# One transformer block with mixed attention, memory attention and a 32-expert layer

A Trainium2 kernel in raw Bass, and a series of changes to it. Each change is traced through the code, then its result is given.

The kernel takes 256 tokens of width 1024 through three kinds of attention heads, a memory attention and a layer of 32 experts, with each engine running its own program. Up to the expert layer TensorE keeps its transposes in PSUM banks 0 to 3 and its products, apart from the discarded ones of `keep_busy`, in banks 4 to 7, and each bank is reused after a semaphore count shows that its earlier content has been taken out. In the expert layer 64 tokens at a time are gathered, multiplied by weights that the sync queue streams through a ring of ten slots, and scattered back into `X`. Before the first scatter, `give_biases` multiplies the transposed gates by the experts' output biases into the scatter banks, and VectorE adds the product to `X`. Many SBUF tiles share the bytes of one scratch region, so the semaphores also order the reuse of that memory.

## The inputs

The reference program's inputs, by name, type and shape:

~~~text
x: float32 [1, 256, 1024]
mem: float32 [1, 256, 1024]
positions: int32 [1, 256]
g_mix: float32 [1, 1024]
w_in: float32 [1, 1024, 2596]
b_forget: float32 [1, 4]
g_qa: float32 [1, 64]
g_ka: float32 [1, 64]
g_cq: float32 [1, 384]
g_ckv: float32 [1, 256]
w_uq: float32 [1, 384, 576]
w_ukv: float32 [1, 256, 768]
g_qb: float32 [1, 96]
g_kb: float32 [1, 96]
g_qc: float32 [1, 64]
g_kc: float32 [1, 64]
g_group: float32 [1, 1024]
w_out: float32 [1, 1024, 1024]
g_xmem: float32 [1, 1024]
g_mem: float32 [1, 1024]
w_mq: float32 [1, 1024, 256]
w_mkv: float32 [1, 1024, 512]
g_qm: float32 [1, 64]
g_km: float32 [1, 64]
w_mo: float32 [1, 256, 1024]
g_ffn: float32 [1, 1024]
w_router: float32 [1, 1024, 32]
b_router: float32 [1, 32]
w_e1: float32 [1, 32, 1024, 2048]
b_e1: float32 [1, 32, 2048]
w_e2: float32 [1, 32, 1024, 1024]
b_e2: float32 [1, 32, 1024]
~~~

## The kernel

This version passes the check below. Parts that the changes do not touch are left out, as marked.

~~~python
import itertools
import math
import numpy as np
import concourse.bass as bass
from concourse import mybir
F32 = mybir.dt.float32
I32 = mybir.dt.int32
ALU = mybir.AluOpType
ACT = mybir.ActivationFunctionType
AX = mybir.AxisListType
P = 128
D = 1024
T = 256
NT = T // P
KC = D // P
HD = 64
FOX_H, MLA_H, DIL_H, MEM_H = 4, 6, 6, 4
Q_RANK, KV_RANK = 384, 256
NOPE, ROPE = 64, 32
QK = NOPE + ROPE
ROT = HD // 4
THETA = 500000.0
EPS = 1e-6
BIG = 1e30
E = 32
F = 1024
SLOTS = 64
MAX_ROUNDS = T // SLOTS
STEPS = E * MAX_ROUNDS
ALPHA, LIMIT = 1.702, 7.0
WIDTHS = [("qa", 256), ("ka", 256), ("va", 256), ("fa", 4), ("cq", Q_RANK), ("ckv", KV_RANK),
          ("kr", ROPE), ("qc", 384), ("kc", 384), ("vc", 384)]
COL = {}
# ... lines 34 to 37 left out
IN_W = _at
CHUNKS = {"cq": ("cq", "cq", 65536), "ckv": ("ckv", "kr", 77824), "qk": ("qa", "ka", 0), "vf": ("va", "fa", 16384),
          "qc": ("qc", "qc", 24704), "kc": ("kc", "kc", 36992), "vc": ("vc", "vc", 49280)}
CHUNKS = {n: (COL[a][0], COL[b][1], at) for n, (a, b, at) in CHUNKS.items()}
UNIT_NAMES = [f"{k}{h}" for k, n in (("f", FOX_H), ("m", MLA_H), ("d", DIL_H)) for h in range(n)]
U_OF = {n: u for u, n in enumerate(UNIT_NAMES)}
W1_ROWS, W2_ROWS = 2, 4
W1_UNITS, W2_UNITS = KC // W1_ROWS, F // P // W2_ROWS
UNIT = 2 * F * W1_ROWS
RING = 10
GROUP = 5
PER_STEP = W1_UNITS + W2_UNITS
MORE = (0, 35, 30, 35)
AT_TURN, AT_SCATTER, AT_GATHER, AT_GATHER_TURN, AT_HIDDEN = 1, (3, 5), 4, 6, 1
B_W1, B_W2, B_SCAT, B_GATHER, B_HID = 0, 2, 3, 5, 6
def build(nc, x, mem, positions, g_mix, w_in, b_forget, g_qa, g_ka, g_cq, g_ckv, w_uq, w_ukv,
          g_qb, g_kb, g_qc, g_kc, g_group, w_out, g_xmem, g_mem, w_mq, w_mkv, g_qm, g_km,
          w_mo, g_ffn, w_router, b_router, w_e1, b_e1, w_e2, b_e2, out):
    base = 16512
    def at(name, shape, off, dt=F32):
        return nc.alloc_sbuf_tensor_at(name, shape, dt, offset=base + off)
    ring = [at(f"ring{k}", [P, UNIT], 16384 * a) for k, a in enumerate((0, 1, 2, 3, 6, 7, 8, 9, 4, 5))]
    win = {n: at(f"w_in_{n}", [P, KC, b - a], o) for n, (a, b, o) in CHUNKS.items()}
# ... lines 61 to 90 left out
    Z = 163840
    X = at("x_sb", [P, NT, D], Z)
    H = at("h_sb", [P, NT, D], Z + 8192)
# ... lines 94 to 102 left out
    more_i, more_groups = more[:, 0:1], more[:, 1:2]
    ident = at("ident", [P, P], Z + 23744)
    U = at("upper", [P, 3, P], Z + 24256)
    stat = at("stat", [P, 448], Z + 25792)
# ... lines 107 to 111 left out
    SG = {}
# ... lines 113 to 118 left out
        SG[n_] = late_smalls[:, small_at:small_at + w_] if small_at < 160 else smalls[:, small_at - 160:small_at - 160 + w_]
        small_at += w_
    O = Z + 29824
    hT = at("h_T", [P, KC, T], O)
    SCR = at("scratch", [P, 2560], O + 8192)
    Sb, Pb, PTb = (SCR[:, 768 * k:768 * k + 768].rearrange("p (b n) -> p b n", b=2) for k in range(3))
    Pm = at("mem_probs", [P, NT, 4 * T], O + 8192)
    junk_x1 = Pm[:, 1, :]
    rt = at("route", [P, 8, NT, 36], O + 8192)
    gate_twice = at("gate_twice", [P, NT, 3 * E], O + 10496)
    Hs = at("hidden", [P, F], O)
    xgT = at("xg_T", [P, KC // 2, 2, SLOTS], O + 4096)
    xg = at("xg_rows", [P, D // 2], O + 6144)
    glu = at("glu", [P, KC // 2, 2, SLOTS], O + 8192)
    lin = at("lin", [P, KC // 2, 2, SLOTS], O + 10240)
    sig = at("sig", [P, KC // 2, 2, SLOTS], O + 12288)
    actT = at("act_T", [P, KC // 2, 2, SLOTS], O + 14336)
    Ys = at("y_sb", [P, D // 2], O + 16384)
    b2s = at("b2_sb", [P, D // 2], O + 16384)
    rt_gateT = at("gate_T", [P, T], Z + 24256)
    PS = nc.alloc_psum_tensor("banks", [P, 8, 512], F32)
    sems = {}
    def S(name):
        if name not in sems:
            sems[name] = nc.alloc_semaphore(name)
        return sems[name]
    V, G, A, TE = nc.vector, nc.gpsimd, nc.scalar, nc.tensor
    REQ = {"x": 2, "latents": 4, "fox": 16, "mla": 24, "mem": 2, "dil": 24, "mem_k": 8, "groups": 4, "group_d": 2,
           "x1_0": 1, "x1_1": 1, "x2_0": 1, "x2_1": 1}
    NREQ = sum(REQ.values())
    REQ_AT = dict(zip(REQ, itertools.accumulate(REQ.values(), initial=0)))
    REQ_NO = {n: k for k, n in enumerate(REQ)}
    def cols_of(kind, name):
        a = kind * NREQ + REQ_AT[name]
        return stat[:, a:a + REQ[name]]
# ... lines 154 to 175 left out
    ATT = list(units())
# ... lines 177 to 182 left out
    def row_cols(q):
        a = P * W1_ROWS * (q // W1_ROWS) + q % W1_ROWS
        return slice(a, a + W1_ROWS * (P - 1) + 1, W1_ROWS)
    def hidden_cols(q, par):
        a = 2 * (P * W2_ROWS * (q // W2_ROWS) + q % W2_ROWS) + par
        return slice(a, a + 2 * W2_ROWS * (P - 1) + 1, 2 * W2_ROWS)
    class Banks:
        def __init__(self, first):
            self.first, self.n = first, 0
        def next(self):
            self.n += 1
            return PS[:, self.first + (self.n - 1) % 4, :]
    made, turned_no, left_no = {}, {}, {}
    def bank_of(name):
        return PS[:, 4 + (made[name] - 1) % 4, :]
    def heads(ap, h):
        return ap.rearrange("p t (h d) -> p t h d", h=h)
# ... lines 200 to 202 left out
    def _(pe):
        product, turn = Banks(4), Banks(0)
        held = [None] * 4
        def into(name, release=None):
            bank = product.next()
            made[name] = product.n
            slot = (product.n - 1) % 4
            for sem, count in held[slot] or ():
                pe.wait_ge(S(sem), count)
            if release is None:
                left_no[name] = len(left_no) + 1
                release = [("mm_out", left_no[name])]
            held[slot] = release
            return bank
        def turn_blocks(name, blocks, rows=P):
            bank = turn.next()
            turned_no[name] = turn.n
            if turn.n > 4:
                pe.wait_ge(S("turned_out"), turn.n - 4)
            for k, src in enumerate(blocks):
                ins = TE.transpose(bank[0:rows, P * k:P * k + P], src, ident[:])
            ins.then_inc(S("turned"), 1)
        def keep_busy(n):
            pe.wait_ge(S("turned_out"), turn.n - 3)
            for _ in range(n):
                TE.matmul(PS[:, turn.n % 4, 0:P], ident[:], ident[:], start=True, stop=True)
        def turn_rows(name, src, t):
            for half in range(2):
                turn_blocks(f"{name}{t}{half}", [src[:, t, P * c:P * c + P] for c in range(4 * half, 4 * half + 4)])
# ... lines 232 to 237 left out
        def rows(t):
            return lambda c: hT[:, c, t * P:(t + 1) * P]
# ... lines 240 to 243 left out
        def score(name):
            u = U_OF[name]
            q, k = ATT[u][0:2]
            cols = 384
            bank = into("score_" + name)
            TE.matmul(bank[:, 0:cols - 256], q[:, 0:P], k[:, 0:cols - 256], start=True, stop=True)
            TE.matmul(bank[:, cols - 256:cols], q[:, P:2 * P], k[:, 0:256], start=True,
                      stop=True).then_inc(S("mm_done"), 1)
        def turn_p(name):
            u = U_OF[name]
            cols = 384
            pe.wait_ge(S("exped"), u + 1)
            turn_blocks("p_" + name, [Pb[:, u % 2, a:a + P] for a in range(0, cols, P)])
# ... lines 257 to 267 left out
        def memory(name, t, a):
            multiply(f"{name}{t}", rows(t), lambda c: wmkv[:, c, a:a + 256], KC)
        def merge(name, t, half, chunks):
            multiply(f"{name}{t}{half}", lambda c: hT[:, chunks[c], t * P:(t + 1) * P],
                     lambda c: wout[:, chunks[c], 512 * half:512 * half + 512], len(chunks))
# ... lines 273 to 309 left out
        TE.matmul(bank[:, 4:8], U[:, 2, :], logf[:, 0, :], start=True, stop=False)
        TE.matmul(bank[:, 4:8], U[:, 0, :], logf[:, 1, :], start=False, stop=True).then_inc(S("mm_done"), 1)
        for h in range(FOX_H):
            bank = into(f"bias{h}")
            TE.matmul(bank[:, 0:P], logfb[:, 0, h, :], U[:, 0, :], start=True, stop=True)
            TE.matmul(bank[:, P:2 * P], logfb[:, 0, h, :], U[:, 2, :], start=True, stop=False)
            TE.matmul(bank[:, P:2 * P], logfb[:, 1, h, :], U[:, 0, :], start=False,
                      stop=True).then_inc(S("mm_done"), 1)
        pe.wait_ge(S("turned_out"), turned_no["fox1"])
        score("f0")
# ... lines 320 to 372 left out
            turn_blocks(f"dil{w}b", [proj[:, t, q0 + 384 * w + 2 * P:q0 + 384 * w + 3 * P] for t in range(NT)])
        value("m5")
        pe.wait_ge(S("turned_out"), turned_no["dil1b"])
        score("d0")
        score("d1")
        memory("mem_v", 1, 256)
        turn_p("d0")
        score("d2")
        turn_p("d1")
        keep_busy(7)
        pe.wait_ge(S("groups_normed"), 1)
        for t in range(NT):
            turn_blocks(f"h{t}a", [H[:, t, P * c:P * c + P] for c in range(4)])
            turn_blocks(f"h{t}b", [H[:, t, 4 * P:5 * P]])
        value("d0")
        value("d1")
        pe.wait_ge(S("w_out_in"), 16)
        pe.wait_ge(S("turned_out"), turned_no["h1b"])
        merge("wo", 0, 0, range(5))
# ... lines 392 to 407 left out
        for k in range(8):
            ins = TE.transpose(bank[:, 64 * k:64 * k + 64], b1s[:, hidden_cols(k // 2, k % 2)], ident[0:64, 0:64])
        ins.then_inc(S("turned"), 1)
        turn_p("d5")
# ... lines 412 to 417 left out
        def out_d(t, half):
            pe.wait_ge(S("turned_out"), turned_no[f"hd{t}"])
            merge("wd", t, half, range(5, KC))
        def turn_x_half(name, added_name, t, half):
            pe.wait_ge(S("mm_out"), left_no[f"{added_name}{t}{half}"])
            turn_blocks(f"{name}{t}{half}", [X[:, t, P * c:P * c + P] for c in range(4 * half, 4 * half + 4)])
        def turn_x(name, added_name, t):
            for half in range(2):
                turn_x_half(name, added_name, t, half)
        def queries(t):
            bank = into(f"q{t}", [("q_left", t + 1)])
            for j in range(2):
                for c in range(KC):
                    if j == 0 and c % 4 == 0:
                        pe.wait_ge(S("turned_out"), turned_no[f"x1_{t}{c // 4}"])
                    ins = TE.matmul(bank[:, P * j:P * j + P], wmq[:, c, P * j:P * j + P], hT[:, c, t * P:(t + 1) * P],
                                    start=(c == 0), stop=(c == KC - 1))
            ins.then_inc(S("mm_done"), 1)
        def query_sums(t):
            pe.wait_ge(S("q_squared"), t + 1)
            bank = into(f"ss{t}")
            for j in range(2):
                ins = TE.matmul(bank[:, j:4:2], qsq[:, j, t * P:(t + 1) * P], halves, start=True, stop=True)
            ins.then_inc(S("mm_done"), 1)
        def mem_scores(t):
            pe.wait_ge(S("q_left"), t + 1)
            banks = [into(f"s{par}{t}", [("mem_exped", 4 * t + 2 * par + 2)]) for par in range(2)]
            for j in range(2):
                for par in range(2):
                    r = 64 * par
                    ins = TE.matmul(banks[par][:, T * j:T * j + T], qmT[r:r + 64, j, t * P:(t + 1) * P],
                                    memT[r:r + 64, j, :], start=True, stop=True)
                    if j == 1:
                        ins.then_inc(S("mm_done"), 1)
        def turn_probs(t):
            for par in range(2):
                pe.wait_ge(S("probs_normed"), 2 * t + par + 1)
                turn_blocks(f"pm{t}{par}", [Pm[:, t, 512 * par + P * k:512 * par + P * k + P] for k in range(4)])
        def mem_values(t):
            pe.wait_ge(S("turned_out"), turned_no[f"pm{t}1"])
            bank = into(f"o{t}", [("o_left", t + 1)])
            for j in range(2):
                for c in range(2):
                    for par in range(2):
                        a = 256 + 64 * (2 * j + par)
                        b = 512 * par + 256 * j + P * c
                        ins = TE.matmul(bank[64 * par:64 * par + 64, P * j:P * j + P], KVm[:, c, a:a + 64],
                                        H[:, t, b:b + P], start=(c == 0), stop=(c == 1))
            ins.then_inc(S("mm_done"), 1)
        def mem_out(t):
            pe.wait_ge(S("o_left"), t + 1)
            for half in range(2):
                multiply(f"mo{t}{half}", lambda c: omT[:, c, t * P:(t + 1) * P],
                         lambda c: wmo[:, c, 512 * half:512 * half + 512], 2)
        def route(t, half):
            if half == 0:
                into(f"router{t}")
            pe.wait_ge(S("turned_out"), turned_no[f"x2_{t}{half}"])
            for c in range(4 * half, 4 * half + 4):
                ins = TE.matmul(bank_of(f"router{t}")[:, 0:E], hT[:, c, t * P:(t + 1) * P], router_w[:, c, :],
                                start=(c == 0), stop=(c == KC - 1))
            if half == 1:
                ins.then_inc(S("mm_done"), 1)
        out_d(0, 0)
        out_d(0, 1)
        out_d(1, 0)
        turn_x("x1_", "wd", 0)
        out_d(1, 1)
        pe.wait_ge(S("w_mq_scaled"), 1)
        queries(0)
        turn_x("x1_", "wd", 1)
        query_sums(0)
        mem_scores(0)
        queries(1)
        keep_busy(5)
        turn_probs(0)
        query_sums(1)
        mem_scores(1)
        pe.wait_ge(S("w_mo_in"), 16)
        mem_values(0)
        mem_out(0)
        turn_probs(1)
        keep_busy(2)
        mem_values(1)
        turn_x("x2_", "mo", 0)
        mem_out(1)
        pe.wait_ge(S("router_scaled"), 1)
        turn_x_half("x2_", "mo", 1, 0)
        route(0, 0)
        turn_x_half("x2_", "mo", 1, 1)
        route(0, 1)
        route(1, 0)
        route(1, 1)
        mask = rt[:, 5]
        keep_busy(5)
        bank = into("ranks")
        pe.wait_ge(S("mask_ready"), 1)
        TE.matmul(bank[:, 0:E], U[:, 1, :], mask[:, 0, 0:E], start=True, stop=True)
        TE.matmul(bank[:, E:2 * E], U[:, 2, :], mask[:, 0, 0:E], start=True, stop=False)
        pe.wait_ge(S("mask_ready"), 2)
        TE.matmul(bank[:, E:2 * E], U[:, 1, :], mask[:, 1, 0:E], start=False, stop=True).then_inc(S("mm_done"), 1)
        bank = into("count", [("counted", 1)])
        assert product.n % 4 == 1
        TE.matmul(bank[:, 0:E], U[:, 2, :], mask[:, 0, 0:E], start=True, stop=False)
        TE.matmul(bank[:, 0:E], U[:, 2, :], mask[:, 1, 0:E], start=False, stop=True).then_inc(S("mm_done"), 1)
        def turn_gates():
            pe.wait_ge(S("gates_doubled"), 1)
            for t in range(NT):
                ins = TE.transpose(PS[0:3 * E, B_HID, P * t:P * t + P], gate_twice[:, t, :], ident[:])
            ins.then_inc(S("gates_turned"), 1)
        def gather(i):
            pe.wait_ge(S("hot_made"), i + 1)
            if not (isinstance(i, int) and i == 0):
                pe.wait_ge(S("xgT_out"), i)
            for t in range(NT):
                for h in range(2):
                    ins = TE.matmul(PS[SLOTS * h:SLOTS * h + SLOTS, B_GATHER, :], hot[:, t, :],
                                    H[:, t, 512 * h:512 * h + 512], start=(t == 0), stop=(t == NT - 1))
            ins.then_inc(S("gathered"), 1)
        def turn_gathered(i):
            pe.wait_ge(S("xg_out"), i + 1)
            for q in range(KC // 2):
                ins = TE.transpose(PS[:, B_GATHER, P * q:P * q + P], xg[:, row_cols(q)], ident[:])
            ins.then_inc(S("xg_turned"), 1)
        def turn_hot(i):
            pe.wait_ge(S("added"), NT * (i + 1))
            pe.wait_ge(S("hotg_made"), i + 1)
            for t in range(NT):
                ins = TE.transpose(PS[:, B_SCAT, t * P:(t + 1) * P], hotg[:, t, :], ident[:])
            ins.then_inc(S("hot_turned"), 1)
        def scatter(i, t, first=B_SCAT):
            pe.wait_ge(S("hotT_out"), i + 1)
            pe.wait_ge(S("y_out"), i + 1)
            if t and first == B_SCAT:
                pe.wait_ge(S("added"), NT * (i + 1) + t)
            for h in range(2):
                a = SLOTS * h
                ins = TE.matmul(PS[:, first + h, :], hotT[a:a + SLOTS, t * P:(t + 1) * P], Ys[a:a + SLOTS, :],
                                start=True, stop=True)
            ins.then_inc(S("scattered"), 1)
        def give_biases(t):
            if t:
                pe.wait_ge(S("added"), t)
            else:
                pe.wait_ge(S("gateT_out"), 1)
                pe.wait_ge(S("b2_in"), 32)
                pe.wait_ge(S("counted"), 1)
            for b in range(2):
                r = slice(64 * b, 64 * b + E)
                ins = TE.matmul(PS[:, B_SCAT + b, :], rt_gateT[r, t * P:(t + 1) * P], b2s[r, :], start=True, stop=True)
            ins.then_inc(S("scattered"), 1)
        def multiply_w1(i, units, c):
            u, j = c // W1_ROWS, c % W1_ROWS
            slot, loads = units(u)
            if j == 0:
                pe.wait_ge(S(f"landed{slot}"), 16 * loads)
            if c == 0:
                pe.wait_ge(S("xgT_out"), i + 1)
                if not (isinstance(i, int) and i == 0):
                    pe.wait_ge(S("hidden_out"), i)
            left = xgT[:, c % 4, c // 4, :]
            for b in range(2):
                for h in range(2):
                    ins = TE.matmul(PS[SLOTS * h:SLOTS * h + SLOTS, B_W1 + b, :], left,
                                    ring[slot][:, 2 * F * j + F * h + 512 * b:2 * F * j + F * h + 512 * b + 512],
                                    start=(c == 0), stop=(c == KC - 1))
            if j == W1_ROWS - 1:
                ins.then_inc(S("w1_used"), 1)
        def multiply_w2(i, units, pair, last=False):
            for c in (2 * pair, 2 * pair + 1):
                k, j = c // W2_ROWS, c % W2_ROWS
                slot, loads = units(k)
                if j == 0:
                    pe.wait_ge(S(f"landed{slot}"), 16 * loads)
                elif last and j == 2:
                    pe.wait_ge(S(f"rest_landed{k}"), 16)
                if c == 0:
                    pe.wait_ge(S("act_ready"), i + 1)
                    if not (isinstance(i, int) and i == 0):
                        pe.wait_ge(S("y_out"), i)
                for h in range(2):
                    ins = TE.matmul(PS[SLOTS * h:SLOTS * h + SLOTS, B_W2, :], actT[:, c % 4, c // 4, :],
                                    ring[slot][:, D * j + 512 * h:D * j + 512 * h + 512],
                                    start=(c == 0), stop=(c == KC - 1))
                if j == W2_ROWS - 1:
                    ins.then_inc(S("w2_used"), 1)
        def turn_hidden(i):
            pe.wait_ge(S("hidden_out"), i + 1)
            if not (isinstance(i, int) and i == 0):
                pe.wait_ge(S("lin_summed"), i)
            for par in range(2):
                for q in range(KC // 2):
                    ins = TE.transpose(PS[:, B_HID + par, P * q:P * q + P],
                                       Hs[:, hidden_cols(q, par)], ident[:])
            ins.then_inc(S("hidden_turned"), 1)
        def first(n):
            return lambda k: (n + k, 1)
        def of_group(g, n):
            return lambda k: ((n + k) % RING, 3 * g + ((n + k) // RING + 2))
        def step(g, q):
            i = GROUP * g + (2 + q)
            w1, w2 = of_group(g, PER_STEP * q), of_group(g, PER_STEP * q + W1_UNITS)
            for c in range(KC):
                multiply_w1(i, w1, c)
                if c == AT_TURN:
                    turn_hot(i - 2)
                if c in AT_SCATTER:
                    scatter(i - 2, AT_SCATTER.index(c))
                if c == AT_GATHER:
                    gather(i + 1)
                if c == AT_GATHER_TURN:
                    turn_gathered(i + 1)
            for k in range(KC // 2):
                multiply_w2(i - 1, w2, k)
                if k == AT_HIDDEN:
                    turn_hidden(i)
        pe.wait_ge(S("turned_out"), turn.n)
        pe.wait_ge(S("mm_out"), len(left_no))
        pe.wait_ge(S("rows_gained"), NT)
        gather(0)
        keep_busy(2)
        turn_gathered(0)
        turn_gates()
        for c in range(KC):
            multiply_w1(0, first(0), c)
            if c == AT_GATHER:
                gather(1)
            if c == AT_GATHER_TURN:
                turn_gathered(1)
        give_biases(0)
        for c in range(KC):
            multiply_w1(1, first(4), c)
            if c == 1:
                pe.wait_ge(S("more_known"), 1)
                turn_hidden(0)
            if c == AT_GATHER:
                gather(2)
            if c == AT_GATHER_TURN:
                turn_gathered(2)
        for k in range(KC // 2):
            multiply_w2(0, first(8), k)
            if k == 0:
                give_biases(1)
            if k == AT_HIDDEN:
                turn_hidden(1)
        groups = pe.value_load(more_groups[0:1, 0:1], min_val=0, max_val=sum(MORE) // GROUP) + (E - 2) // GROUP
        nn = GROUP * groups + 2
        with pe.Fori(0, groups) as g:
            for q in range(GROUP):
                step(g, q)
        last_units = of_group(groups, 0)
        turn_hot(nn - 2)
        multiply_w2(nn - 1, last_units, 0, last=True)
        scatter(nn - 2, 0)
        multiply_w2(nn - 1, last_units, 1, last=True)
        scatter(nn - 2, 1)
        multiply_w2(nn - 1, last_units, 2, last=True)
        turn_hot(nn - 1)
        multiply_w2(nn - 1, last_units, 3, last=True)
        scatter(nn - 1, 0)
        scatter(nn - 1, 1, B_W1)
    @blk.sync
    def _(sp):
        for t in range(NT):
            sp.dma_start(X[:, t, :], x[0, t * P:(t + 1) * P, :]).then_inc(S(f"x{t}_in"), 16)
        w_in_v = w_in[0].rearrange("(c p) n -> p c n", p=P)
        def load_w_in(n):
            a, b, _ = CHUNKS[n]
            sp.dma_start(win[n][:], w_in_v[:, :, a:b]).then_inc(S(f"w_in_{n}_in"), 16)
# ... lines 687 to 701 left out
        def load_w1(e, u, slot):
            sp.dma_start(ring[slot][:], w1_v[e, u]).then_inc(S(f"landed{slot}"), 16)
        def load_w2(e, k, slot):
            sp.dma_start(ring[slot][:], w2_v[e, k]).then_inc(S(f"landed{slot}"), 16)
# ... lines 706 to 718 left out
        sp.wait_ge(S("mm_done"), made["value_d5"])
        for u in range(2):
            load_w1(1, u, 4 + u)
        for k in range(W2_UNITS):
            load_w2(0, k, 8 + k)
        sp.wait_ge(S("mm_done"), made["wd11"])
        for u in (1, 2):
            load_w1(0, u, u)
        sp.wait_ge(S("turned"), turned_no["pm11"])
        for h in range(2):
            sp.dma_start(b2s[64 * h:64 * h + E, :], b_e2[0, :, 512 * h:512 * h + 512]).then_inc(S("b2_in"), 16)
        sp.wait_ge(S("mm_done"), made["mo11"])
        load_w1(1, 2, 6)
        sp.wait_ge(S("squared"), REQ_NO["x2_1"] + 1)
        sp.wait_ge(S("rows_gained"), NT)
        load_w1(1, 3, 7)
        def wait_used(g, n):
            i = GROUP * g + (2 + n // PER_STEP)
            r = n % PER_STEP
            if r < W1_UNITS:
                sp.wait_ge(S("w1_used"), W1_UNITS * i + (r + 1))
            else:
                sp.wait_ge(S("w2_used"), W2_UNITS * i + (r - W1_UNITS + 1 - W2_UNITS))
        def load_group(g, first=False):
            for n in range(PER_STEP * GROUP):
                if first and n < RING:
                    if n < 2 * W1_UNITS:
                        sp.wait_ge(S("w1_used"), n + 1)
# ... lines 747 to 754 left out
                if r < W1_UNITS:
                    load_w1(i % E if first else bass.ds(i % E, 1), r, slot)
                else:
                    load_w2((i - 1) % E if first else bass.ds((i - 1) % E, 1), r - W1_UNITS, slot)
        load_group(0, first=True)
        sp.wait_ge(S("more_known"), 1)
        groups = sp.value_load(more_groups[0:1, 0:1], min_val=0, max_val=sum(MORE) // GROUP) + (E - 2) // GROUP
        with sp.Fori(1, groups) as g:
            load_group(g)
        for k in range(W2_UNITS):
            wait_used(groups - 1, PER_STEP * GROUP - RING + k)
            sp.dma_start(ring[k][:, 0:2 * D], w2_v[E - 1, k, :, 0:2 * D]).then_inc(S(f"landed{k}"), 16)
            sp.dma_start(ring[k][:, 2 * D:], w2_v[E - 1, k, :, 2 * D:]).then_inc(S(f"rest_landed{k}"), 16)
        for k in range(2 * NT):
            t, a = k // 2, slice(512 * (k % 2), 512 * (k % 2) + 512)
            sp.wait_ge(S("half_done"), k + 1)
            sp.dma_start(out[0, t * P:(t + 1) * P, a], X[:, t, a]).then_inc(S("stored"), 16)
        sp.wait_ge(S("stored"), 32 * NT)
    @blk.gpsimd
    def _(pool):
        n = [0]
        def link(ins):
            n[0] += 1
            ins.then_inc(S("pool_chain"), 1)
            pool.wait_ge(S("pool_chain"), n[0])
        inv = rope[:, 7, 0, :]
        for i in range(16):
# ... lines 782 to 787 left out
        G.iota(mtmp_i[:, 0, P:3 * P], pattern=[[-1, 2 * P]], base=1024 + P, channel_multiplier=1)
        link(G.memset(ident[:], 0.0))
        G.affine_select(out=ident[:], in_=ident[:], pattern=[[-1, P]], compare_op=ALU.not_equal, fill=1.0,
                        base=0, channel_multiplier=1)
        G.affine_select(out=NBs[:, 0, 0:P], in_=NBs[:, 0, 0:P], pattern=[[-1, P]], compare_op=ALU.is_ge,
# ... lines 793 to 813 left out
        for w in (1, 0):
            if w == 0:
                pool.wait_ge(S("mla_q_normed"), 1)
            for t in range(NT):
# ... lines 818 to 822 left out
                if (w, t) == (0, 1):
                    last.then_inc(S("mla_rotated"), 1)
                else:
                    link(last)
# ... lines 827 to 829 left out
        for t in range(NT):
# ... lines 831 to 837 left out
            if t == 1:
                last.then_inc(S("dil_rotated"), 1)
            else:
                link(last)
# ... lines 842 to 858 left out
        def hot_for_gather(i):
# ... lines 860 to 865 left out
            ins.then_inc(S("hot_made"), 1)
        def hot_for_scatter(i, first=False):
            if not first:
                pool.wait_ge(S("hot_turned"), i)
# ... lines 870 to 886 left out
    def _(act):
# ... lines 888 to 890 left out
        act.dma_start(pos_i[:], positions[0].rearrange("(t p) -> p t", p=P),
                      allow_slow_non_contiguous=True).then_inc(S("pos_in"), 16)
        act.dma_start(gain0[:], g_mem[0].partition_broadcast(P)).then_inc(S("g_mem_in"), 16)
        def leave(name, out_ap, k, cols, rows=P):
# ... lines 895 to 949 left out
        for k, g in ((0, g_xmem), (1, g_ffn)):
            act.dma_start(gcol[:, k, :], g[0].rearrange("(c p) -> p c", p=P),
                          allow_slow_non_contiguous=True).then_inc(S("g_columns_in"), 16)
        act.wait_ge(S("mla_ready"), 1)
        act.wait_ge(S("squares_read"), 1)
# ... lines 955 to 1043 left out
        def probs_leave(t):
            for par in range(2):
                leave(f"pm{t}{par}", H[:, t, 512 * par:512 * par + 512], None, 512)
        def square_row(name, t, last, junk_row):
            act.wait_ge(S("mm_out"), left_no[last])
            square(name, [(junk_row, X[:, t, :], cols_of(0, name))])
        act.wait_ge(S("mm_done"), made["wd01"])
# ... lines 1051 to 1056 left out
        def o_leaves(t):
            act.wait_ge(S("mm_done"), made[f"o{t}"])
            A.copy(omT[:, :, t * P:(t + 1) * P],
                   bank_of(f"o{t}")[:, 0:2 * P].rearrange("p (j n) -> p j n", j=2)).then_inc(S("o_left"), 1)
        mem_exps(0)
# ... lines 1062 to 1075 left out
            if half == 1:
                ins.then_inc(S("squared"), 1)
            leave(f"x2_1{half}", hT[:, 4 * half:4 * half + 4, P:2 * P], 4, 512)
        act.wait_ge(S("logits_ready"), 1)
        for t in range(NT):
            ins = A.activation(rt[:, 4, t, 0:E], rt[:, 0, t, 0:E], ACT.Exp, bias=rt[:, 2, t, 0:1])
        ins.then_inc(S("gates_exped"), 1)
        def gates_leave():
            act.wait_ge(S("gates_turned"), 1)
            A.copy(rt_gateT[0:3 * E, :], PS[0:3 * E, B_HID, 0:T]).then_inc(S("gateT_out"), 1)
        def xg_leaves(i):
            act.wait_ge(S("gathered"), i + 1)
            if not (isinstance(i, int) and i == 0):
                act.wait_ge(S("xg_turned"), i)
            A.copy(xg[:], PS[:, B_GATHER, :]).then_inc(S("xg_out"), 1)
        def xgT_leaves(i):
            act.wait_ge(S("xg_turned"), i + 1)
            if not (isinstance(i, int) and i == 0):
                act.wait_ge(S("w1_used"), W1_UNITS * i)
            A.copy(xgT[:].rearrange("p q h s -> p (q h s)"), PS[:, B_GATHER, :]).then_inc(S("xgT_out"), 1)
        def hidden_leaves(i):
            act.wait_ge(S("w1_used"), W1_UNITS * (i + 1))
            if not (isinstance(i, int) and i == 0):
                act.wait_ge(S("hidden_turned"), i)
            A.copy(Hs[:], PS[:, B_W1:B_W1 + 2, :].rearrange("p b n -> p (b n)")).then_inc(S("hidden_out"), 1)
        def gate_leaves(i):
            act.wait_ge(S("glu_ready"), i + 1)
            if not (isinstance(i, int) and i == 0):
                act.wait_ge(S("act_ready"), i)
            A.activation(sig[:], glu[:], ACT.Sigmoid, scale=ALPHA).then_inc(S("sig_ready"), 1)
        def y_leaves(i):
            act.wait_ge(S("w2_used"), W2_UNITS * (i + 1))
            act.wait_ge(S("scattered"), NT * (i + 1))
            A.copy(Ys[:], PS[:, B_W2, :]).then_inc(S("y_out"), 1)
        def hot_leaves(i):
            act.wait_ge(S("hot_turned"), i + 1)
            A.copy(hotT[:], PS[:, B_SCAT, 0:T]).then_inc(S("hotT_out"), 1)
        xg_leaves(0)
        xgT_leaves(0)
# ... lines 1115 to 1121 left out
        xgT_leaves(2)
        nn = act.value_load(more_i[0:1, 0:1], min_val=0, max_val=sum(MORE)) + E
        with act.Fori(2, nn) as i:
            y_leaves(i - 2)
            gate_leaves(i - 1)
            hot_leaves(i - 2)
            xg_leaves(i + 1)
            hidden_leaves(i)
            xgT_leaves(i + 1)
        gate_leaves(nn - 1)
        y_leaves(nn - 2)
        hot_leaves(nn - 2)
        hot_leaves(nn - 1)
        y_leaves(nn - 1)
    @blk.vector
    def _(dve):
        product = Banks(4)
        chain = [0]
        req = [0]
        left = [0]
        def link(ins):
            chain[0] += 1
            ins.then_inc(S("dve_chain"), 1)
            dve.wait_ge(S("dve_chain"), chain[0])
# ... lines 1146 to 1153 left out
        def after_leaving():
            dve.wait_ge(S("mm_out"), left[0])
        def roots(name, parts):
            assert REQ_NO[name] == req[0]
            req[0] += 1
            ss, v, y, w = (cols_of(kind, name) for kind in range(4))
            for a, b, count in parts:
                ins = V.tensor_scalar(v[:, a:b], ss[:, a:b], 1.0 / count, EPS, ALU.mult, ALU.add)
            link(ins)
            newton(v, y, w)
            return y
# ... lines 1165 to 1175 left out
        def squared(name):
            dve.wait_ge(S("squared"), REQ_NO[name] + 1)
# ... lines 1178 to 1186 left out
        def gain_heads(ap, g, h, d):
            return V.tensor_tensor(ap, ap, g.unsqueeze(1).unsqueeze(1).to_broadcast([P, NT, h, d]), ALU.mult)
# ... lines 1189 to 1195 left out
        def score(name):
            u = U_OF[name]
            nb, scale = ATT[u][3:5]
            cols = 384
            c = 2 * (u % 2)
            b = take("score_" + name)
            if u >= 2:
                dve.wait_ge(S("exped"), u - 1)
            V.scalar_tensor_tensor(out=Sb[:, u % 2, 0:cols], in0=b[:, 0:cols], scalar=scale, in1=nb,
                                   op0=ALU.mult, op1=ALU.subtract).then_inc(S("mm_out"), 1)
            after_leaving()
            for t, (a, e) in enumerate([(0, cols - 256), (cols - 256, cols)]):
                ins = V.tensor_reduce(rowmax[:, c + t:c + t + 1], Sb[:, u % 2, a:e], AX.X, ALU.max, negate=True)
            ins.then_inc(S("scored"), 1)
# ... lines 1210 to 1218 left out
        def add_out(name):
            b = take(name)
            t, half = int(name[2]), int(name[3])
            ap = X[:, t, 512 * half:512 * half + 512]
            V.tensor_tensor(ap, ap, b, ALU.add).then_inc(S("mm_out"), 1)
# ... lines 1224 to 1432 left out
        def mem_peaks(t):
            for par in range(2):
                k = 4 * t + 2 * par
                b = take(f"s{par}{t}").rearrange("p (j m) -> p j m", j=2)
                ins = V.tensor_reduce(q_peak[:, k:k + 2], b, AX.X, ALU.max, negate=True)
            link(ins)
            a = slice(4 * t, 4 * t + 4)
            V.tensor_tensor(q_bias[:, a], q_peak[:, a], q_y[:, a], ALU.mult).then_inc(S("probs_scaled"), 1)
        def mem_norm(t):
            for par in range(2):
# ... lines 1443 to 1446 left out
                V.tensor_tensor(p, p, q_inv[:, k:k + 2].unsqueeze(2).to_broadcast([P, 2, T]),
                                ALU.mult).then_inc(S("probs_normed"), 1)
        L, top, rep, ex, mask, gate, rank = rt[:, 0], rt[:, 1], rt[:, 3], rt[:, 4], rt[:, 5], rt[:, 6], rt[:, 7]
        def choose(t):
            V.scalar_tensor_tensor(out=L[:, t, 0:E], in0=take(f"router{t}")[:, 0:E], scalar=y2[t], in1=SG["b_router"],
# ... lines 1452 to 1464 left out
        query_leaves(1)
        mem_norm(0)
        query_roots(1)
        mem_peaks(1)
        mem_norm(1)
        product.next()
        add_out("mo00")
        add_out("mo01")
        V.memset(L[:, :, E:], 3e38)
        V.memset(gate_twice[:], 0.0)
        squared("x2_0")
        roots("x2_0", [(0, 1, D)])
        product.next()
        add_out("mo10")
        add_out("mo11")
        squared("x2_1")
        assert REQ_NO["x2_1"] == req[0]
        req[0] += 1
        x2_v, x2_y, x2_w = (cols_of(kind, "x2_1") for kind in (1, 2, 3))
# ... lines 1484 to 1497 left out
        ins.then_inc(S("hot_made"), 1)
        V.tensor_scalar(rt[:, 2, :, 0:1], top[:, :, 4:5], -1.0, None, ALU.mult).then_inc(S("logits_ready"), 1)
        for r in range(1, MAX_ROUNDS):
            V.tensor_scalar(slot_of[:, :, E * r:E * r + E], rank[:, :, 0:E], -1.0 - SLOTS * r, None, ALU.add)
        dve.wait_ge(S("gates_exped"), 1)
        link(V.tensor_tensor(ex[:, :, 0:E], ex[:, :, 0:E], mask[:, :, 0:E], ALU.mult))
        link(V.tensor_reduce(rt[:, 2, :, 8], ex[:, :, 0:E], AX.X, ALU.add))
        link(V.reciprocal(rt[:, 2, :, 9], rt[:, 2, :, 8]))
        V.tensor_tensor(gate[:, :, 0:E], ex[:, :, 0:E], rt[:, 2, :, 9:10].to_broadcast([P, NT, E]),
                        ALU.mult).then_inc(S("gate_ready"), 1)
        dve.wait_ge(S("gate_ready"), 1)
        V.tensor_copy(gate_twice[:, :, 0:E], gate[:, :, 0:E])
        V.tensor_copy(gate_twice[:, :, 2 * E:], gate[:, :, 0:E]).then_inc(S("gates_doubled"), 1)
        for r in range(MAX_ROUNDS):
            ins = V.tensor_copy(gate_of[:, :, E * r:E * r + E], gate[:, :, 0:E])
        ins.then_inc(S("tables_made"), 1)
        most = rt[:, 2, 0, 12:20]
        b = take("count")
        V.tensor_reduce(most[:, 0:1], b[:, 0:E], AX.X, ALU.max).then_inc(S("counted"), 1)
        dve.wait_ge(S("counted"), 1)
        for r in range(1, MAX_ROUNDS):
            ins = V.tensor_scalar(most[:, r:r + 1], most[:, 0:1], SLOTS * r + 0.5, float(MORE[r]), ALU.is_gt, ALU.mult)
# ... lines 1520 to 1523 left out
        V.tensor_scalar(more_groups, most[:, 4:5], 1.0 / GROUP, None, ALU.mult).then_inc(S("more_known"), 1)
        def add(i, t, first=B_SCAT):
            dve.wait_ge(S("scattered"), NT * (i + 1) + t + 1)
            V.tensor_tensor(X[:, t, :], X[:, t, :], PS[:, first:first + 2, :].rearrange("p b n -> p (b n)"),
                            ALU.add).then_inc(S("added"), 1)
        def glu_sum(i):
            bias = [b1T[:, bass.ds(i % E, 1), par:16:2].rearrange("p a (h q) -> p (a q) h", h=2).unsqueeze(3)
                    .to_broadcast([P, KC // 2, 2, SLOTS]) for par in range(2)]
            hidden = [PS[:, B_HID + par, :].rearrange("p (q h s) -> p q h s", q=KC // 2, h=2) for par in range(2)]
            n = i + 1
            dve.wait_ge(S("hidden_turned"), n)
            V.tensor_tensor(glu[:], hidden[0], bias[0], ALU.add).then_inc(S("glu_summed"), 1)
            V.tensor_tensor(lin[:], hidden[1], bias[1], ALU.add).then_inc(S("lin_summed"), 1)
            dve.wait_ge(S("glu_summed"), n)
            V.tensor_scalar(glu[:], glu[:], LIMIT, None, ALU.min).then_inc(S("glu_ready"), 1)
            dve.wait_ge(S("lin_summed"), n)
            V.tensor_scalar(lin[:], lin[:], LIMIT, -LIMIT, ALU.min, ALU.max).then_inc(S("lin_ready"), 1)
            dve.wait_ge(S("lin_ready"), n)
            dve.wait_ge(S("glu_ready"), n)
            V.scalar_tensor_tensor(out=lin[:], in0=lin[:], scalar=1.0, in1=glu[:], op0=ALU.add,
                                   op1=ALU.mult).then_inc(S("glu_lin_ready"), 1)
        def activate(i):
            n = i + 1
            dve.wait_ge(S("sig_ready"), n)
            dve.wait_ge(S("glu_lin_ready"), n)
            if not (isinstance(i, int) and i == 0):
                dve.wait_ge(S("w2_used"), W2_UNITS * i)
            V.tensor_tensor(actT[:], lin[:], sig[:], ALU.mult).then_inc(S("act_ready"), 1)
        add(-1, 0)
        glu_sum(0)
        activate(0)
        add(-1, 1)
        nn = dve.value_load(more_i[0:1, 0:1], min_val=0, max_val=sum(MORE)) + E
        with dve.Fori(2, nn) as i:
            glu_sum(i - 1)
            activate(i - 1)
            for t in range(NT):
                add(i - 2, t)
        glu_sum(nn - 1)
        activate(nn - 1)
        for t in range(NT):
            add(nn - 2, t)
        for t in range(NT):
            dve.wait_ge(S("added"), NT * nn)
            dve.wait_ge(S("scattered"), NT * nn + t + 1)
            first = (B_SCAT, B_W1)[t]
            for half in range(2):
                a = slice(512 * half, 512 * half + 512)
                V.tensor_tensor(X[:, t, a], X[:, t, a], PS[:, first + half, :], ALU.add).then_inc(S("half_done"), 1)
    block.__exit__(None, None, None)
_INS = ["x", "mem", "positions", "g_mix", "w_in", "b_forget", "g_qa", "g_ka", "g_cq", "g_ckv", "w_uq", "w_ukv",
        "g_qb", "g_kb", "g_qc", "g_kc", "g_group", "w_out", "g_xmem", "g_mem", "w_mq", "w_mkv", "g_qm", "g_km",
        "w_mo", "g_ffn", "w_router", "b_router", "w_e1", "b_e1", "w_e2", "b_e2"]
_OUTS = [((1, T, D), "float32")]
def kernel(**inputs):
    import numpy as _np
    import concourse.bacc as _bacc
    from concourse import mybir as _mybir
# ... lines 1582 to 1584 left out
    for name in _INS:
        a = _np.ascontiguousarray(inputs[name])
        arrays[f"in_{name}_dram"] = a
        args.append(nc.dram_tensor(f"in_{name}_dram", a.shape, _mybir.dt.from_np(a.dtype), kind="ExternalInput").ap())
    for i, (shape, dtype) in enumerate(_OUTS):
        dt = _mybir.dt.from_np(_np.dtype(dtype))
        args.append(nc.dram_tensor(f"out_{i}_dram", shape, dt, kind="ExternalOutput").ap())
# ... lines 1592 to 1596 left out
~~~

## The check

Each version is built for the chip and then run in the instruction-level simulator with its race detector on. The run must end, and the outputs must be finite and agree with the reference within bounds. A version can fail by a data race (a PSUM bank conflict among them), a semaphore race, a deadlock, NaN or inf, wrong values, a read of memory that it has not written, or a refusal by the build. The simulator fills memory that was never written with NaN and refuses most reads of bytes that still belong to an earlier tile.

## Change 1, to the kernel above

This one passes the check and is taken as given; some later changes start from it.

~~~diff
--- before.py
+++ after.py
@@ -644,7 +644,6 @@
                 gather(1)
             if c == AT_GATHER_TURN:
                 turn_gathered(1)
-        give_biases(0)
         for c in range(KC):
             multiply_w1(1, first(4), c)
             if c == 1:
@@ -656,8 +655,8 @@
                 turn_gathered(2)
         for k in range(KC // 2):
             multiply_w2(0, first(8), k)
-            if k == 0:
-                give_biases(1)
+            if k in (0, 2):
+                give_biases(k // 2)
             if k == AT_HIDDEN:
                 turn_hidden(1)
         groups = pe.value_load(more_groups[0:1, 0:1], min_val=0, max_val=sum(MORE) // GROUP) + (E - 2) // GROUP
@@ -1128,11 +1127,11 @@
             xg_leaves(i + 1)
             hidden_leaves(i)
             xgT_leaves(i + 1)
+        y_leaves(nn - 2)
         gate_leaves(nn - 1)
-        y_leaves(nn - 2)
         hot_leaves(nn - 2)
+        y_leaves(nn - 1)
         hot_leaves(nn - 1)
-        y_leaves(nn - 1)
     @blk.vector
     def _(dve):
         product = Banks(4)
@@ -1471,7 +1470,6 @@
         add_out("mo00")
         add_out("mo01")
         V.memset(L[:, :, E:], 3e38)
-        V.memset(gate_twice[:], 0.0)
         squared("x2_0")
         roots("x2_0", [(0, 1, D)])
         product.next()
@@ -1549,10 +1547,10 @@
             if not (isinstance(i, int) and i == 0):
                 dve.wait_ge(S("w2_used"), W2_UNITS * i)
             V.tensor_tensor(actT[:], lin[:], sig[:], ALU.mult).then_inc(S("act_ready"), 1)
-        add(-1, 0)
         glu_sum(0)
         activate(0)
-        add(-1, 1)
+        for t in range(NT):
+            add(-1, t)
         nn = dve.value_load(more_i[0:1, 0:1], min_val=0, max_val=sum(MORE)) + E
         with dve.Fori(2, nn) as i:
             glu_sum(i - 1)
~~~

## Change 2, on top of change 1

~~~diff
--- before.py
+++ after.py
@@ -379,7 +379,6 @@
         turn_p("d0")
         score("d2")
         turn_p("d1")
-        keep_busy(7)
         pe.wait_ge(S("groups_normed"), 1)
         for t in range(NT):
             turn_blocks(f"h{t}a", [H[:, t, P * c:P * c + P] for c in range(4)])
@@ -489,7 +488,6 @@
         query_sums(0)
         mem_scores(0)
         queries(1)
-        keep_busy(5)
         turn_probs(0)
         query_sums(1)
         mem_scores(1)
@@ -497,7 +495,6 @@
         mem_values(0)
         mem_out(0)
         turn_probs(1)
-        keep_busy(2)
         mem_values(1)
         turn_x("x2_", "mo", 0)
         mem_out(1)
@@ -1127,11 +1124,11 @@
             xg_leaves(i + 1)
             hidden_leaves(i)
             xgT_leaves(i + 1)
+        gate_leaves(nn - 1)
         y_leaves(nn - 2)
-        gate_leaves(nn - 1)
         hot_leaves(nn - 2)
+        hot_leaves(nn - 1)
         y_leaves(nn - 1)
-        hot_leaves(nn - 1)
     @blk.vector
     def _(dve):
         product = Banks(4)
@@ -1470,6 +1467,7 @@
         add_out("mo00")
         add_out("mo01")
         V.memset(L[:, :, E:], 3e38)
+        V.memset(gate_twice[:], 0.0)
         squared("x2_0")
         roots("x2_0", [(0, 1, D)])
         product.next()
~~~

The change removes three keep_busy calls, restores the memset of gate_twice, and puts gate_leaves and hot_leaves earlier among the last ScalarE copies. Two things are to be checked: whether the wait on turned_out inside turn_blocks by itself proves that each bank has been read before it is rewritten, and whether the memset of gate_twice comes after turn_probs(0) has read those bytes of Pm.

`keep_busy` calls no `turn.next()` and carries no `then_inc`. With N turns made it waits for `turned_out` at N - 3 and writes bank N % 4. The next `turn_blocks` is turn N + 1: it waits for N + 1 - 4 = N - 3 and writes bank N % 4, last used by turn N - 3. Count and bank are the same, so ahead of `h0a` and `pm00` nothing is lost. The third call waited for three less than `mem_values(1)` does with `turned_no[f"pm{t}1"]`.

`gate_twice` takes bytes 10496 to 11264 counted from `O`, which are columns 576:768 of `Pm[:, 0, :]`; the turn `pm01` reads them. On TensorE `mem_out(0)` follows that turn, and MATMULs complete in program order by the TensorE page of the Trainium skill. On VectorE the memset stands behind `add_out("mo01")`, whose operand is the second product of `mem_out(0)`, the same place as in the kernel above. The transposes have read the bytes by then. The removed calls raised no semaphore, so they were no part of that order.

Verdict: it passes the check.

Result: the version passed the check.

## Change 3, on top of change 1

~~~diff
--- before.py
+++ after.py
@@ -509,7 +509,6 @@
         route(1, 0)
         route(1, 1)
         mask = rt[:, 5]
-        keep_busy(5)
         bank = into("ranks")
         pe.wait_ge(S("mask_ready"), 1)
         TE.matmul(bank[:, 0:E], U[:, 1, :], mask[:, 0, 0:E], start=True, stop=True)
@@ -521,9 +520,9 @@
         TE.matmul(bank[:, 0:E], U[:, 2, :], mask[:, 0, 0:E], start=True, stop=False)
         TE.matmul(bank[:, 0:E], U[:, 2, :], mask[:, 1, 0:E], start=False, stop=True).then_inc(S("mm_done"), 1)
         def turn_gates():
-            pe.wait_ge(S("gates_doubled"), 1)
+            pe.wait_ge(S("gate_ready"), 1)
             for t in range(NT):
-                ins = TE.transpose(PS[0:3 * E, B_HID, P * t:P * t + P], gate_twice[:, t, :], ident[:])
+                ins = TE.transpose(PS[0:E, B_HID, P * t:P * t + P], rt[:, 6, t, 0:E], ident[:])
             ins.then_inc(S("gates_turned"), 1)
         def gather(i):
             pe.wait_ge(S("hot_made"), i + 1)
@@ -1127,11 +1126,11 @@
             xg_leaves(i + 1)
             hidden_leaves(i)
             xgT_leaves(i + 1)
+        gate_leaves(nn - 1)
         y_leaves(nn - 2)
-        gate_leaves(nn - 1)
         hot_leaves(nn - 2)
+        hot_leaves(nn - 1)
         y_leaves(nn - 1)
-        hot_leaves(nn - 1)
     @blk.vector
     def _(dve):
         product = Banks(4)
@@ -1470,6 +1469,7 @@
         add_out("mo00")
         add_out("mo01")
         V.memset(L[:, :, E:], 3e38)
+        V.memset(gate_twice[:], 0.0)
         squared("x2_0")
         roots("x2_0", [(0, 1, D)])
         product.next()
~~~

The change removes keep_busy(5) before the ranks, has turn_gates transpose rt[:, 6] into PS[0:E] after gate_ready, restores the memset of gate_twice, and reorders the last ScalarE copies. Two things are to be checked: whether the matmuls into ranks need no ordering from the removed wait on turned_out, and whether rows 64:96 of rt_gateT hold the gates when give_biases reads them.

`keep_busy(5)` wrote one of banks 0 to 3, which `turn = Banks(0)` hands out. `ranks` takes a bank of `product = Banks(4)`, one of 4 to 7; `into("ranks")` waits for that bank's release, and the `mask_ready` waits at 1 and 2 cover `mask`. Neither bank nor operand depends on `turned_out`, so the first place holds.

`turn_gates` now writes `PS[0:E, B_HID, ...]`, partitions 0 to 31 of bank 6. `gates_leave` still copies `PS[0:3 * E, B_HID, 0:T]`, so rows 64:96 of `rt_gateT` receive whatever partitions 64 to 95 of bank 6 held. By `assert product.n % 4 == 1`, `count` lies in bank 4, `ranks` in 7 and `router1` in 6. Columns 0:32 of those rows are therefore raw router products of tokens 192 to 223, and the other columns hold older products.

`give_biases` with `b = 1` takes rows 64:96 and multiplies them, in place of gates, by the bias columns 512:1024. `add(-1, t)` puts the result into the upper half of `X`, and the output carries it.

Verdict: it gives wrong values.

Result: the version gave wrong values.

~~~text
output 0 (1, 256, 1024): relative error 2.004e+00 (under 2e-2 is asked for); farthest at (0, 16, 811): -379.4044494628906 for 5.810866355895996
~~~

## Change 4, on top of change 1

~~~diff
--- before.py
+++ after.py
@@ -1081,7 +1081,8 @@
         ins.then_inc(S("gates_exped"), 1)
         def gates_leave():
             act.wait_ge(S("gates_turned"), 1)
-            A.copy(rt_gateT[0:3 * E, :], PS[0:3 * E, B_HID, 0:T]).then_inc(S("gateT_out"), 1)
+            for r in (0, 64):
+                A.copy(rt_gateT[r:r + E, :], PS[r:r + E, B_HID, 0:T]).then_inc(S("gateT_out"), 1)
         def xg_leaves(i):
             act.wait_ge(S("gathered"), i + 1)
             if not (isinstance(i, int) and i == 0):
@@ -1127,11 +1128,11 @@
             xg_leaves(i + 1)
             hidden_leaves(i)
             xgT_leaves(i + 1)
+        gate_leaves(nn - 1)
         y_leaves(nn - 2)
-        gate_leaves(nn - 1)
         hot_leaves(nn - 2)
+        hot_leaves(nn - 1)
         y_leaves(nn - 1)
-        hot_leaves(nn - 1)
     @blk.vector
     def _(dve):
         product = Banks(4)
@@ -1470,6 +1471,7 @@
         add_out("mo00")
         add_out("mo01")
         V.memset(L[:, :, E:], 3e38)
+        V.memset(gate_twice[:], 0.0)
         squared("x2_0")
         roots("x2_0", [(0, 1, D)])
         product.next()
~~~

The change splits the copy in gates_leave into two copies of E rows that each increment gateT_out, restores the memset of gate_twice, and reorders the last ScalarE copies. Two things are to be checked: whether the wait in give_biases for gateT_out at 1 covers both copies into rt_gateT, and whether turn_hidden(0) writes bank B_HID only after both copies have read it.

`gates_leave` now raises `gateT_out` to 2, while `give_biases(0)` waits for 1, which shows only rows 0:32. The call stands behind `multiply_w2(0, first(8), 0)`, whose wait for `act_ready` at 1 needs `activate(0)` and so `sig_ready` from `gate_leaves(0)` on ScalarE. In the kernel above `give_biases(0)` waits for `gateT_out` ahead of `turn_hidden(0)`, and `gate_leaves(0)` needs `glu_ready`, which needs `turn_hidden(0)`. With `gate_leaves(0)` queued first that passing kernel would wait in a circle, so both copies are queued ahead of it. ScalarE's queue is strict FIFO by the PSUM page of the Trainium skill; rows 64:96 are written before the matmul reads them.

`turn_hidden(0)` follows waits on ScalarE counts, `xgT_out` at 2 and `hidden_out` at 1, and no wait for `gateT_out`. The printed code of the version it starts from, a passing one, shows no other path, so its single copy is queued ahead of an instruction that raises such a count. The two copies take that one's place with nothing between them, so both reads of bank 6 precede the write.

Verdict: it passes the check.

Result: the version passed the check.

## Change 5, on top of change 1

~~~diff
--- before.py
+++ after.py
@@ -125,7 +125,8 @@
     Pm = at("mem_probs", [P, NT, 4 * T], O + 8192)
     junk_x1 = Pm[:, 1, :]
     rt = at("route", [P, 8, NT, 36], O + 8192)
-    gate_twice = at("gate_twice", [P, NT, 3 * E], O + 10496)
+    rt_gateT = at("gate_T", [E, T], O + 10496)
+    b2s = at("b2_sb", [E, D], O + 12288)
     Hs = at("hidden", [P, F], O)
     xgT = at("xg_T", [P, KC // 2, 2, SLOTS], O + 4096)
     xg = at("xg_rows", [P, D // 2], O + 6144)
@@ -134,8 +135,6 @@
     sig = at("sig", [P, KC // 2, 2, SLOTS], O + 12288)
     actT = at("act_T", [P, KC // 2, 2, SLOTS], O + 14336)
     Ys = at("y_sb", [P, D // 2], O + 16384)
-    b2s = at("b2_sb", [P, D // 2], O + 16384)
-    rt_gateT = at("gate_T", [P, T], Z + 24256)
     PS = nc.alloc_psum_tensor("banks", [P, 8, 512], F32)
     sems = {}
     def S(name):
@@ -521,9 +520,9 @@
         TE.matmul(bank[:, 0:E], U[:, 2, :], mask[:, 0, 0:E], start=True, stop=False)
         TE.matmul(bank[:, 0:E], U[:, 2, :], mask[:, 1, 0:E], start=False, stop=True).then_inc(S("mm_done"), 1)
         def turn_gates():
-            pe.wait_ge(S("gates_doubled"), 1)
+            pe.wait_ge(S("gate_ready"), 1)
             for t in range(NT):
-                ins = TE.transpose(PS[0:3 * E, B_HID, P * t:P * t + P], gate_twice[:, t, :], ident[:])
+                ins = TE.transpose(PS[0:E, B_HID, P * t:P * t + P], rt[:, 6, t, 0:E], ident[:])
             ins.then_inc(S("gates_turned"), 1)
         def gather(i):
             pe.wait_ge(S("hot_made"), i + 1)
@@ -560,11 +559,11 @@
                 pe.wait_ge(S("added"), t)
             else:
                 pe.wait_ge(S("gateT_out"), 1)
-                pe.wait_ge(S("b2_in"), 32)
+                pe.wait_ge(S("b2_in"), 16)
                 pe.wait_ge(S("counted"), 1)
             for b in range(2):
-                r = slice(64 * b, 64 * b + E)
-                ins = TE.matmul(PS[:, B_SCAT + b, :], rt_gateT[r, t * P:(t + 1) * P], b2s[r, :], start=True, stop=True)
+                ins = TE.matmul(PS[:, B_SCAT + b, :], rt_gateT[:, t * P:(t + 1) * P], b2s[:, 512 * b:512 * b + 512],
+                                start=True, stop=True)
             ins.then_inc(S("scattered"), 1)
         def multiply_w1(i, units, c):
             u, j = c // W1_ROWS, c % W1_ROWS
@@ -724,8 +723,7 @@
         for u in (1, 2):
             load_w1(0, u, u)
         sp.wait_ge(S("turned"), turned_no["pm11"])
-        for h in range(2):
-            sp.dma_start(b2s[64 * h:64 * h + E, :], b_e2[0, :, 512 * h:512 * h + 512]).then_inc(S("b2_in"), 16)
+        sp.dma_start(b2s[:], b_e2[0]).then_inc(S("b2_in"), 16)
         sp.wait_ge(S("mm_done"), made["mo11"])
         load_w1(1, 2, 6)
         sp.wait_ge(S("squared"), REQ_NO["x2_1"] + 1)
@@ -1081,7 +1079,7 @@
         ins.then_inc(S("gates_exped"), 1)
         def gates_leave():
             act.wait_ge(S("gates_turned"), 1)
-            A.copy(rt_gateT[0:3 * E, :], PS[0:3 * E, B_HID, 0:T]).then_inc(S("gateT_out"), 1)
+            A.copy(rt_gateT[:], PS[0:E, B_HID, 0:T]).then_inc(S("gateT_out"), 1)
         def xg_leaves(i):
             act.wait_ge(S("gathered"), i + 1)
             if not (isinstance(i, int) and i == 0):
@@ -1127,11 +1125,11 @@
             xg_leaves(i + 1)
             hidden_leaves(i)
             xgT_leaves(i + 1)
+        gate_leaves(nn - 1)
         y_leaves(nn - 2)
-        gate_leaves(nn - 1)
         hot_leaves(nn - 2)
+        hot_leaves(nn - 1)
         y_leaves(nn - 1)
-        hot_leaves(nn - 1)
     @blk.vector
     def _(dve):
         product = Banks(4)
@@ -1504,8 +1502,6 @@
         V.tensor_tensor(gate[:, :, 0:E], ex[:, :, 0:E], rt[:, 2, :, 9:10].to_broadcast([P, NT, E]),
                         ALU.mult).then_inc(S("gate_ready"), 1)
         dve.wait_ge(S("gate_ready"), 1)
-        V.tensor_copy(gate_twice[:, :, 0:E], gate[:, :, 0:E])
-        V.tensor_copy(gate_twice[:, :, 2 * E:], gate[:, :, 0:E]).then_inc(S("gates_doubled"), 1)
         for r in range(MAX_ROUNDS):
             ins = V.tensor_copy(gate_of[:, :, E * r:E * r + E], gate[:, :, 0:E])
         ins.then_inc(S("tables_made"), 1)
~~~

The change drops gate_twice, keeps one copy of the gates and of the biases in E rows, moves rt_gateT into the scratch region and b2s within it, and reorders the last ScalarE copies. Two things are to be checked: whether the load of b2s starts only after the last use of Pm[:, 1, :], and whether lin, sig and actT are first written only after both give_biases calls have read rt_gateT and b2s.

`b2s` now takes bytes 12288 to 16384, counted from `O`, in 32 partitions, the bytes of `Pm[:, 1, :]`. Its load waits for `turned` at `turned_no["pm11"]`, raised by the last transposes of `turn_probs(1)`, so those reads are over when it starts.

The same bytes are `sig` (12288 to 14336) and `actT` (14336 to 16384). The printed code awaits `b2_in` only in `give_biases(0)`, which stands behind `multiply_w2(0, first(8), 0)` and its wait for `act_ready` at 1. `activate(0)` raises that count after `sig_ready`, from the Sigmoid in `gate_leaves(0)`. The Sigmoid waits for `glu_ready`, which rests on `hidden_turned` and `hidden_out`; nothing on this path waits for `b2_in`. It writes `sig` without order against the load's write of `b2s`: a data race.

A second fault follows. `sig` and `actT` replace `b2s`, and `lin` (10240 to 12288) replaces `rt_gateT` (10496 to 11520), all before `give_biases` reads. Those matmuls come after the Sigmoid, so the race is met first.

Verdict: it fails with a data race.

Result: the version failed with a data race.

~~~text
RaceCondition: Single-core race (core 0)
WRITE(sig_126) without proper synchronization with prior op WRITE(b2_sb_120) that updates b2_in to 16, but this WRITE only waited on b2_in >= 0. The prior op is SDMA packets on HWDGE queue of SP (qSPDynamicHW) engines 0,1,2,3,4,5,6,7,8,9,10,11,12,13,14,15 (#38 on engine 0).
Prior Instruction I-1801 :  SP DMACopy wait:S[turned]>=55 out=[dt.float32@b2_sb_120_set:[[1024, 32], [1, 1024]]] in=[dt.float32@in_b_e2_dram_set:[[1024, 32], [1, 1024]]] queue=qSPDynamicHW mode=Copy oob_is_err=True cce_op=AluOpType.bypass single_packet=False ant_dge_precooked=True  update:S[b2_in]+=16
[cut]
~~~

## Change 6, to the kernel above

~~~diff
--- before.py
+++ after.py
@@ -489,7 +489,6 @@
         query_sums(0)
         mem_scores(0)
         queries(1)
-        keep_busy(5)
         turn_probs(0)
         query_sums(1)
         mem_scores(1)
@@ -497,7 +496,6 @@
         mem_values(0)
         mem_out(0)
         turn_probs(1)
-        keep_busy(2)
         mem_values(1)
         turn_x("x2_", "mo", 0)
         mem_out(1)
~~~

The change removes the keep_busy(5) call before turn_probs(0) and the keep_busy(2) call before mem_values(1). Two things are to be checked: whether the wait on turned_out inside turn_blocks by itself frees each of banks 0 to 3 before turn_probs rewrites it, and whether mem_values(1) still waits until all the transposed probabilities it reads are in H.

`keep_busy(5)` stood directly ahead of `turn_probs(0)`. With N turns made it waited for `turned_out` at N - 3 and wrote bank N % 4, without `turn.next()` and without a `then_inc`. `pm00` is turn N + 1: it waits for N + 1 - 4 = N - 3 and writes bank N % 4, whose previous user is turn N - 3. `pm01`, `pm10` and `pm11` wait for N - 2, N - 1 and N and take the other three banks, last used by those very turns. Each bank is covered by the transposes' own wait, and the numbering does not move.

At `mem_values(1)` the latest turn is `pm11`, so `keep_busy(2)` waited for `turned_no["pm11"] - 3`. `mem_values(1)` itself waits for `turned_out` at `turned_no[f"pm{t}1"]`, three counts more. `probs_leave(1)` puts `pm10` into columns 0:512 of `H[:, 1, :]` and `pm11` into 512:1024; the matmuls read from `512 * par + 256 * j + P * c`, with 896:1024 the highest range. The stronger wait remains, so the products read complete probabilities.

Verdict: it passes the check.

Result: the version passed the check.
